# A change to a kernel

A Trainium2 kernel in raw Bass for eight cores. Each change is traced through the code before it is run; then its result is given, and at the end why.

## The inputs

From the reference program:

~~~python
D_MODEL = 1024
BATCH = 16
SEQ = 2048
DEPTH = 1
HEAD_DIM = 64
ATTN_HEADS = 8
ATTN_WIDTH = ATTN_HEADS * HEAD_DIM
ROPE_DIM = HEAD_DIM // 4
ROPE_THETA = 500000.0
DILATED_PATTERNS = ((128, 1), (512, 4), (2048, 16))
HG_HEADS = 4
HG_EXPAND = 128
HG_VDIM = 128
HG_KDIM = HG_HEADS * HG_EXPAND
HG_WIDTH = HG_HEADS * HG_VDIM
HG_CHUNK = 64
MIX_WIDTH = ATTN_WIDTH + HG_WIDTH
IN_SIZES = (ATTN_WIDTH, ATTN_WIDTH, ATTN_WIDTH, HG_KDIM, HG_KDIM, HG_WIDTH, HG_WIDTH)
IN_COLS = sum(IN_SIZES)
D_FF = 2816
EPS = 1e-6
NEG_INF = -1e30
def setup_inputs(seed: int = 0) -> dict:
    key = jax.random.key(seed)
    ks = jax.random.split(key, 20)
    f32 = jnp.float32
    def nrm(k, shape, fan_in):
        return jax.random.normal(k, shape, f32) * (fan_in ** -0.5)
    def gain(k, shape):
        return 1.0 + 0.02 * jax.random.normal(k, shape, f32)
    return {
        'x': jax.random.normal(ks[0], (BATCH, SEQ, D_MODEL), f32),
        'ffn1_norm': gain(ks[1], (DEPTH, D_MODEL)),
        'ffn1_w1': nrm(ks[2], (DEPTH, D_MODEL, D_FF), D_MODEL),
        'ffn1_w3': nrm(ks[3], (DEPTH, D_MODEL, D_FF), D_MODEL),
        'ffn1_w2': nrm(ks[4], (DEPTH, D_FF, D_MODEL), D_FF),
        'mix_norm': gain(ks[5], (DEPTH, D_MODEL)),
        'w_in': nrm(ks[6], (DEPTH, D_MODEL, IN_COLS), D_MODEL),
        'q_norm': gain(ks[7], (DEPTH, HEAD_DIM)),
        'k_norm': gain(ks[8], (DEPTH, HEAD_DIM)),
        'hg_lb_logits': 0.1 * jax.random.normal(ks[9], (DEPTH + 1, HG_KDIM), f32),
        'hg_out_norm': gain(ks[10], (DEPTH, HG_VDIM)),
        'w_out': nrm(ks[11], (DEPTH, MIX_WIDTH, D_MODEL), MIX_WIDTH),
        'ffn2_norm': gain(ks[12], (DEPTH, D_MODEL)),
        'ffn2_w1': nrm(ks[13], (DEPTH, D_MODEL, D_FF), D_MODEL),
        'ffn2_w3': nrm(ks[14], (DEPTH, D_MODEL, D_FF), D_MODEL),
        'ffn2_w2': nrm(ks[15], (DEPTH, D_FF, D_MODEL), D_FF),
    }
~~~

## The kernel

This version passes the check below. Parts that the changes do not touch are left out, as marked.

~~~python
import numpy as np
import ml_dtypes
from collections import deque
from contextlib import ExitStack
import concourse.bass as bass
import concourse.mybir as mybir
from concourse.bass_utils import run_bass_kernel_spmd
F32 = mybir.dt.float32
BF16 = mybir.dt.bfloat16
AF = mybir.ActivationFunctionType
ALU = mybir.AluOpType
AX = mybir.AxisListType
# ... lines 13 to 19 left out
FILL = {"qk": 2, "att": 1, "ig": 0, "hg": 5, "gap": 4}
# ... lines 21 to 26 left out
SEMS = (
# ... lines 28 to 34 left out
    "d_wqkv", "q_mm", "q_va", "q_sq", "q_dv", "q_e", "q_rs", "q_tp", "q_qe", "q_ke", "v_one", "s_v", "d_v1", "d_v2",
    "s_mm", "a_exp", "a_msk", "pv", "o_e", "o_o", "s_den", "d_r8", "o_rc", "s_r8", "d_rb", "o_n0", "o_nm", "s_mx_0", "s_mx_1",
    "d_wi", "d_wg", "ig_mm", "ig_a", "ig_d", "d_wf", "d_wq", "hf_mm", "hq_mm", "h_t", "m_h", "h_af", "h_bt", "h_z", "h_P", "h_S",
    "h_R", "h_kk", "h_kd", "h_qd", "hk_tp", "h_kc", "h_at", "h_am", "h_st", "h_ch", "h_sb", "h_po", "h_sq", "h_e", "h_rs",
    "h_on", "h_ot", "h_oe", "s_ot",
# ... lines 40 to 45 left out
        self.sem = sem
        self.seen = {}
    def wait_ge(self, name, v):
        if v > self.seen.get(name, 0):
            self.e.wait_ge(self.sem[name], v)
            self.seen[name] = v
# ... lines 52 to 80 left out
GROUPS = attention_groups()
NSTEP = len(GROUPS)
NPV = NSTEP - 4
LAST = [max(k for k in range(NSTEP) if GROUPS[k][0] == b) for b in range(4)]
class Plan:
# ... lines 86 to 104 left out
    def group(self, bank=None):
        if bank is None:
            bank = min((b for b in range(3) if self.free_at[b] is not None), key=lambda b: self.free_at[b])
# ... lines 108 to 116 left out
        for p in range(passes):
            for c in range(NFC):
                out.append((kind, c, kind == 0 and s == 0 and p == 0))
    return out
def sequence_2():
    out = []
    for kind, s in ((0, 0), (0, 1), (1, 0), (1, 1)):
        for c in range(4):
            for d in range(8):
                out.append((kind, s, c, d if c % 2 == 0 else 7 - d))
    return out
def loads_2():
    loads, use, last, there, seen = [], [], {}, [], set()
    for g, (kind, s, c, d) in enumerate(GROUP2):
        mine = []
        for half in range(2):
            b = (kind, d, half)
            hit = [n for n in there if loads[n][0] == b]
            if hit:
                n = hit[0]
                there.remove(n)
            else:
                n = len(loads)
                old = there.pop(0) if len(there) == R2 else None
                loads.append((b, kind == 0 and b not in seen, n if old is None else loads[old][2], old))
                seen.add(b)
            there.append(n)
            last[n] = g
            mine.append(n)
        use.append(mine)
    return loads, use, last
SEQ13 = sequence_13()
GROUP2 = sequence_2()
LOAD2, USE2, LAST2 = loads_2()
KIND2 = min(n for n in range(len(LOAD2)) if LOAD2[n][0][0] == 1)
class Walk:
    def __init__(self, C, eng):
        self.C = C
        self.e = eng
        self.q = Queue(eng, C.sem)
        self.pl = Plan()
    def enter(self, conds):
        for name, v in conds:
            self.q.wait_ge(name, v)
    def setup(self): pass
    def tables(self): pass
    def wo_convert(self): pass
    def convert(self, n): pass
    def w13_load(self, n): pass
    def w13_keep(self, n): pass
    def w2_load(self, m): pass
    def w2_keep(self, m): pass
    def h1(self, u, j, bank, need, n, th): pass
    def h3(self, u, b1, j, bank, need, n, c, th): pass
    def xr_load(self, g): pass
    def w2(self, g, bank, need, th, part): pass
    def w2_out(self, g, j, bank): pass
    def x_load(self, it): pass
    def rs_load(self, it): pass
    def square(self, job, k, src, ready, quick, free): pass
    def xo_done(self): pass
    def sums(self, job, j, bank, free): pass
    def spread(self, job): pass
    def rs_store(self, job): pass
    def scale(self, it): pass
    def wqkv_load(self, s, a): pass
    def v_ones(self, s): pass
    def qkv(self, s, a, dt): pass
    def qk_dve(self, s, a, dt): pass
    def qk_turn(self, s, a, dt, free): pass
    def v_store(self, s, a): pass
    def v_load(self, s, a): pass
# ... lines 189 to 194 stand in the diff
    def chunk_mul(self, s, a, b): pass
    def ig_load(self, s, i): pass
    def ig(self, s, tt): pass
    def wf_load(self, s, h): pass
    def wq_load(self, s, h): pass
    def hg_init(self, s): pass
    def hg_f(self, s, b): pass
    def hg_gates(self, s, b): pass
    def hg_q(self, s, b): pass
    def hg_keys(self, s, b): pass
    def hg_kt(self, s, b): pass
    def hg_att(self, s, b): pass
    def hg_state(self, s, b): pass
    def hg_chain(self, s, b): pass
    def hg_po(self, s, b): pass
# ... lines 210 to 215 stand in the diff
    def wo(self, s, c, d): pass
    def finish(self): pass
def new_job(E, acc):
    E.pl.jobs += 1
    E.pl.acc_of[E.pl.jobs - 1] = acc
    return E.pl.jobs - 1
def squares(E, job, k, src, ready):
    pl = E.pl
    acc = pl.acc_of[job]
    free = None
    if k == 0:
        old = pl.last_on.get(acc)
        if old is not None:
            for f in list(pl.fins):
                if f[1] == old:
                    finish(E, f)
            free = pl.fin_mm[old]
        pl.last_on[acc] = job
    quick = ready is None and src["first"] is not None
    E.square(job, k, src, ready, quick, free)
    pl.sq += 1
    if k > 0 and quick:
        pl.ad0 += 1
    elif k > 0:
        pl.ad += 1
    pl.acc[job] = ("n_a0", pl.ad0) if quick else ("n_ad", pl.ad)
def finish(E, f):
    pl = E.pl
    pl.fins.remove(f)
    finish_sum(E, f[1])
    if f[2] is not None:
        push_scale(E, *f[2])
def finish_sum(E, job):
    pl = E.pl
    k = pl.complete()
    pl.fin_at[job] = pl.fin
    if pl.own_bank:
        E.sums(job, k, 3, pl.b3)
        pl.ev += 1
        pl.b3 = [("f_ev", pl.ev)]
    else:
        bank, need = pl.group()
        E.sums(job, k, bank, [("f_ev", need)])
        pl.ev += 1
        pl.free_at[bank] = pl.ev
    pl.fin += 1
    pl.fin_mm[job] = k + 1
    if job >= 2:
        pl.stores.append([3, job])
def push_squares(E, c, job, first=None):
    for k in range(8):
        E.pl.items.append({"what": "sq", "x": "x", "c": c, "k": k, "job": job, "first": None if first is None else 8 * first + k})
    if first is not None:
        E.pl.items.append({"what": "fin", "job": job})
def push_scale(E, src, c, job, gain, kind, at, waits=(), first=None):
    pl = E.pl
    n = pl.bc
    pl.bc += 1
    for k in range(8):
        pl.items.append({"what": "sc", "x": src, "c": c, "k": k, "job": job, "gain": gain, "dst": (kind, at), "n": n, "waits": waits,
                         "first": None if first is None else 8 * first + k})
def tick(E, force=False):
    pl = E.pl
    pl.ticks += 1
    if pl.items:
        it = pl.items[0]
        ready = it["what"] == "fin" or it["first"] is not None or ("i" in it and (force or pl.ticks >= it["asked"] + RXT))
        if ready:
            pl.items.popleft()
            if it["what"] == "fin":
                finish_sum(E, it["job"])
                E.spread(it["job"])
            elif it["what"] == "sq":
                squares(E, it["job"], it["k"], it, None)
                if it["first"] is None:
# ... lines 291 to 294 left out
            else:
                E.scale(it)
                pl.sc += 1
                if it["first"] is None:
# ... lines 299 to 307 left out
    for it in pl.items:
        if it["what"] == "fin" or pl.held == RXT:
            break
        if it["first"] is None and "i" not in it:
# ... lines 312 to 320 left out
def sums_due(E, step=1):
# ... lines 322 to 342 left out
def w2_ahead(E, upto=len(LOAD2)):
    pl = E.pl
    while pl.l2 < min(upto, pl.w2_lim) and (LOAD2[pl.l2][3] is None or LOAD2[pl.l2][3] in pl.free2):
# ... lines 346 to 435 left out
                E.w2_out(g, done, bank)
                pl.ev += 1
                pl.free_at[bank] = pl.ev
                _, _, c, d = GROUP2[g]
                pl.xs[4 * s + c, d] = ("s_xr_%d" % (g % RX), 16 * (g // RX + 1))
                if kind == 0:
                    squares(E, job, k, E.C.xr[g % RX], ("f_ev", pl.ev))
                    pl.xr_sq[g] = pl.sq
                if g + 2 < g_end:
                    E.xr_load(g + 2)
                if k == 7 and kind == 0:
                    pl.fins.append([3, job, ("xs", c, job, 1, "hTm", c) if s == 0 and c >= 2 else None])
                    pl.sjob[4 * s + c] = job
                yield
def fill(E, n):
    pl = E.pl
    for _ in range(n):
        if pl.stream is None:
            return
        try:
            next(pl.stream)
        except StopIteration:
            pl.stream = None
            return
        pl.pieces += 1
        pl.left -= 1
        if pl.converting and pl.pieces % 3 == 0 and pl.nconv < NFC + 16:
            E.convert(pl.nconv)
            pl.nconv += 1
        sums_due(E)
        if pl.pieces % 2 == 0 or len(pl.items) > 2:
            tick(E)
def fill_all(E):
    while E.pl.stream is not None:
        fill(E, 1)
def chain_step(E):
    pl = E.pl
    for item in list(pl.chain):
        age, s, a, b = item
        if age == 2:
            E.chunk_r8(s, a, b)
        elif age == 4:
            E.chunk_rc(s, a, b)
        elif age == 5:
            E.chunk_rb(s, a, b)
        elif age == 7:
            E.chunk_mul(s, a, b)
            pl.chain.remove(item)
            continue
        item[0] += 1
def mixing(E, s):
    pl = E.pl
    for a in range(4):
        for dt in range(9):
            if dt < 8:
                while dt // 2 + 4 * s not in pl.hTm:
                    if (pl.fins or pl.stores) and pl.stream is not None:
                        fill(E, 1)
                    else:
                        sums_due(E)
                    tick(E, True)
                E.qkv(s, a, dt)
            fill(E, 1 if FILL["qk"] else 0)
            if dt < 8:
                E.qk_dve(s, a, dt)
            fill(E, FILL["qk"] - 1 if FILL["qk"] else 0)
            if dt >= 1:
                E.qk_turn(s, a, dt - 1, pl.b3)
                pl.b3 = [("q_ke", (s * 4 + a) * 8 + dt)]
            chain_step(E)
        E.v_store(s, a)
        if a < 3:
# ... lines 508 to 513 stand in the diff
            if k == 4:
# ... lines 515 to 527 stand in the diff
    fill(E, FILL["gap"])
    E.enter([("o_nm", 16 * (s + 1)), ("pv", 4 * NPV * (s + 1)), ("s_mx_0", 16 * 8 * (s + 1)), ("s_mx_1", 16 * 8 * (s + 1))])
    E.enter(pl.b3)
    pl.own_bank = False
    E.wf_load(s, 0)
    E.wq_load(s, 0)
    for tt in range(16):
        E.ig(s, tt)
        fill(E, FILL["ig"])
    E.enter([("ig_a", 32 * (s + 1)), ("ig_d", 16 * (s + 1))])
    E.hg_init(s)
    E.hg_f(s, 0)
    fill(E, 1)
    E.hg_gates(s, 0)
    E.hg_q(s, 0)
    fill(E, 1)
    E.hg_keys(s, 0)
    E.hg_kt(s, 0)
    fill(E, 1)
    n = FILL["hg"]
    pl.converting = s == 0
    for b in range(17):
        if b < 16:
            E.hg_att(s, b)
            E.hg_state(s, b)
        if b < 15:
            E.hg_f(s, b + 1)
            if b in (2, 6, 10):
                E.wf_load(s, b // 4 + 1)
        if b >= 1:
            E.hg_on(s, b - 1)
        if b == 15:
            E.wo_load(s, 1)
        fill(E, n - 5 if n else 0)
        if b < 16:
            E.hg_chain(s, b)
        if b == 15:
            E.mt_load(s, 1)
        fill(E, 1 if n else 0)
        if b >= 1:
            E.hg_ot(s, b - 1)
# ... lines 569 to 574 stand in the diff
                E.wq_load(s, b // 4 + 1)
        if b < 16:
            E.hg_po(s, b)
        if b < 15:
            E.hg_keys(s, b + 1)
        if b < 16:
            E.hg_sq(s, b)
        if b == 15:
            for i in range(4):
                E.xo_load(32 * s + i)
        fill(E, 2 if n else 0)
        if b < 15:
            E.hg_kt(s, b + 1)
        if b == 14:
            E.wo_load(s, 0)
            E.mt_load(s, 0)
        fill(E, 1 if n else 0)
    pl.converting = False
    while pl.left > 24:
        fill(E, 1)
    w13_ahead(E, pl.lag13 + R13)
    pl.own_bank, pl.b3 = True, [("h_oe", 16 * (s + 1))]
    for i in range(4, 6):
        E.xo_load(32 * s + i)
    if s == 0:
        push_scale(E, "xs", 4, pl.sjob[4], 1, "hTm", 4, [("hf_mm", 16), ("hq_mm", 16)])
    job = None
    for i in range(32):
        x, c, d = 32 * s + i, i // 8, i % 8
        if d == 0:
            job = new_job(E, 1 + c % 2)
        E.wo(s, c, d)
        pl.xs[4 * s + c, d] = ("s_xo_%d" % (x % RXO), 16 * (x // RXO + 1))
        squares(E, job, d, E.C.xo[x % RXO], ("wo_ev", x + 1))
        pl.xo_sq[x] = pl.sq
        if d == 7 and c + 2 < 4:
            E.mt_load(s, c + 2)
        if i + 6 < 32:
            E.xo_load(x + 6)
        if d == 7:
            pl.wjob[4 * s + c] = job
            pl.fins.append([4, job, ("xs", 4 * s + c, job, 2, "hT", c, [("f_mm", pl.mm)]) if c < (1 if s == 0 else 2) else None])
        if s == 0 and i == 24:
            push_scale(E, "xs", 5, pl.sjob[5], 1, "hTm", 5, [("wo_mm", 24)])
        if pl.stream is not None:
            fill(E, 1)
        else:
            sums_due(E)
        tick(E)
    fill_all(E)
    if s == 0:
        push_scale(E, "xs", 6, pl.sjob[6], 1, "hTm", 6, [("wo_mm", 32)])
        push_scale(E, "xs", 7, pl.sjob[7], 1, "hTm", 7,
                   [("wo_ev", 32), ("n_sq", pl.sq)] + [("s_xo_%d" % k, 64) for k in range(RXO)])
    else:
        E.xo_done()
def program(E):
    pl = E.pl
    pl.xjob, pl.sjob, pl.wjob, pl.xr_sq, pl.xo_sq = {}, {}, {}, {}, {}
    E.setup()
    w13_ahead(E, R13 - 1)
    for c in range(2):
        pl.xjob[c] = new_job(E, c)
        push_squares(E, c, pl.xjob[c], c)
        push_scale(E, "x", c, pl.xjob[c], 0, "hT", c, (), c)
    def next_first(kind, s, nh, nxt):
        def after(p):
            free = [("f_mm", pl.mm)]
            if (p + 1) * nh < 4:
                for i in range(nh):
                    c = 4 * s + (p + 1) * nh + i
                    push_scale(E, "x" if kind == 0 else "xs", c, pl.xjob[c] if kind == 0 else pl.wjob[c], 0 if kind == 0 else 2, "hT", i, free)
            elif nxt is not None:
# ... lines 648 to 658 left out
    fill(E, 7)
# ... lines 660 to 665 left out
class Tensor(Walk):
    def h1(self, u, j, bank, need, n, th):
        C, q, e = self.C, self.q, self.e
# ... lines 669 to 675 left out
        C, q, e = self.C, self.q, self.e
# ... lines 677 to 681 left out
        C, q, e = self.C, self.q, self.e
# ... lines 683 to 690 left out
        C, q, e = self.C, self.q, self.e
# ... lines 692 to 699 left out
        C, q, e = self.C, self.q, self.e
# ... lines 701 to 703 left out
    def qkv(self, s, a, dt):
        C, q, e = self.C, self.q, self.e
        N = (s * 4 + a) * 8 + dt
        q.wait_ge("d_wqkv", 16 * (s * 4 + a + 1))
        if dt < 2:
            q.wait_ge("a_exp", 2 * NSTEP * (s * 4 + a))
            q.wait_ge("o_e", 4 * (s * 4 + a))
            q.wait_ge("o_o", 4 * (s * 4 + a))
# ... lines 712 to 721 left out
        C, q, e = self.C, self.q, self.e
# ... lines 723 to 730 left out
    def scores(self, s, a, k):
        C, q, e = self.C, self.q, self.e
        P = s * 4 + a
# ... lines 734 to 745 left out
    def values(self, s, a, k):
        if k < 4:
            return
        C, q, e = self.C, self.q, self.e
        P = s * 4 + a
        b, tiles, pvs, m = GROUPS[k]
        V = P * NPV + k - 4
        q.wait_ge("o_e", 4 * P + b)
        q.wait_ge("o_o", 4 * P + b)
        q.wait_ge("d_v1" if pvs[0][0] == 1 else "q_va", 16 * (P + 1) if pvs[0][0] == 1 else 8 * (P + 1))
        q.wait_ge("a_msk", 2 * (NSTEP * P + k) + 2)
        for n, (ten, tile, c0, w, cols, first) in enumerate(pvs):
            for h in range(2):
                ins = e.matmul(C.ps[:, 6 + h, cols], lhsT=C.Vaug[ten][:, tile, 64 * h:64 * h + 128], rhs=C.pt[h][V % 3][:, c0:c0 + w],
                               start=first, stop=False, skip_group_check=True)
        if k in LAST:
            q.wait_ge("d_v2", 16 * (P + 1))
            for r in range(16):
                for h in range(2):
                    ins = e.matmul(C.ps[:, 6 + h, r:r + 497:16], lhsT=C.Vaug[2][:, r, 64 * h:64 * h + 128],
# ... lines 766 to 768 left out
        C, q, e = self.C, self.q, self.e
# ... lines 770 to 782 left out
    def hg_f(self, s, b):
        C, q, e = self.C, self.q, self.e
        B, h = 16 * s + b, b // 4
        q.wait_ge("d_wf", 16 * (4 * s + h + 1))
        q.wait_ge("h_kc", B)
        if b >= 3:
            q.wait_ge("h_oe", B - 2)
# ... lines 790 to 794 left out
        C, q, e = self.C, self.q, self.e
        B, h = 16 * s + b, b // 4
# ... lines 797 to 802 left out
    def hg_kt(self, s, b):
        C, q, e = self.C, self.q, self.e
        B = 16 * s + b
        q.wait_ge("h_kk", B + 1)
        if b >= 2:
            q.wait_ge("h_oe", B - 1)
# ... lines 809 to 812 left out
        C, q, e = self.C, self.q, self.e
        B = 16 * s + b
# ... lines 815 to 820 left out
        C, q, e = self.C, self.q, self.e
        B, h = 16 * s + b, b // 4
# ... lines 823 to 830 left out
        C, q, e = self.C, self.q, self.e
        B, h = 16 * s + b, b // 4
# ... lines 833 to 847 left out
    def hg_ot(self, s, b):
        C, q, e = self.C, self.q, self.e
        B = 16 * s + b
        q.wait_ge("h_on", 4 * (B + 1))
        q.wait_ge("h_t", min(B + 3, 16 * (s + 1)))
        q.wait_ge("h_kc", min(B + 2, 16 * (s + 1)))
        for i in range(4):
            ins = e.transpose(out=C.psb[3][:, i, :], in_=C.on[:, i, :], identity=C.ident)
        ins.then_inc(C.sem["h_ot"], 1)
    def wo(self, s, c, d):
        C, q, e = self.C, self.q, self.e
# ... lines 859 to 862 left out
        q.wait_ge("h_oe", 16 * (s + 1))
# ... lines 864 to 867 left out
        ins.then_inc(C.sem["wo_mm"], 1)
class Scalar(Walk):
    def tables(self):
        C, q, e = self.C, self.q, self.e
        q.wait_ge("c_v", 1)
        e.activation(out=C.lbt[:, 0:4], in_=C.lbt[:, 0:4], func=AF.Tanh, scale=0.5).then_inc(C.sem["c_a"], 1)
    def h1(self, u, j, bank, need, n, th):
        C, q, e = self.C, self.q, self.e
        q.wait_ge("f_ev", self.pl.tu.get(u - 2, 0))
        q.wait_ge("f_mm", j + 1)
        e.activation(out=C.ft[u % 2][:, :], in_=C.ps[:, bank, :], func=AF.Tanh, scale=0.5).then_inc(C.sem["f_tanh"], 1)
    def square(self, job, k, src, ready, quick, free):
        C, q, e, pl = self.C, self.q, self.e, self.pl
        if ready is None:
            q.wait_ge(*C.x_there(src))
            src = C.x_tile(src)
        else:
            q.wait_ge(*ready)
        if k == 0:
            dst = C.acc[pl.acc_of[job]]
            if free is not None:
                q.wait_ge("f_mm", free)
        elif quick:
            dst = C.sqb[pl.ad0 % 2]
            q.wait_ge("n_a0", pl.ad0 - 1)
        else:
            dst = C.sqb[pl.ad % 2]
            q.wait_ge("n_a0", pl.ad0)
            q.wait_ge("n_ad", pl.ad - 1)
        e.activation(out=dst[:, :], in_=src[:, :], func=AF.Square, scale=1.0 / 32.0).then_inc(C.sem["n_sq"], 1)
    def qkv(self, s, a, dt):
        C, q, e = self.C, self.q, self.e
        P = s * 4 + a
        N = P * 8 + dt
        q.wait_ge("v_one", s + 1)
        q.wait_ge("pv", NPV * P)
        q.wait_ge("d_v2", 16 * P)
        q.wait_ge("d_v1", 16 * P)
        q.wait_ge("q_mm", 2 * N + 2)
        b0 = 4 + 2 * (dt % 2)
        e.copy(out=C.Vaug[0].rearrange("p t (k d) -> p t k d", d=64)[:, 2 * dt:2 * dt + 2, 0:3:2, :],
               in_=C.ps[:, b0:b0 + 2, 256:384].rearrange("p t (k d) -> p t k d", d=64)).then_inc(C.sem["q_va"], 1)
        q.wait_ge("q_dv", 7 * (N - 1) + 1)
        e.activation(out=C.sq[:, :, :], in_=C.ps[:, b0:b0 + 2, 0:256], func=AF.Square, scale=0.125).then_inc(C.sem["q_sq"], 1)
    def qk_turn(self, s, a, dt, free):
        C, q, e = self.C, self.q, self.e
        P = s * 4 + a
        N = P * 8 + dt
        q.wait_ge("c_v", 6)
        q.wait_ge("s_mm", 2 * NSTEP * P)
        q.wait_ge("q_tp", N + 1)
        e.activation(out=C.qT[:, dt * 256:(dt + 1) * 256].rearrange("p (a b) -> p a b", b=128), in_=C.psb[3][:, 0:2, :], func=AF.Identity,
                     scale=C.gqk[:, 0:1]).then_inc(C.sem["q_qe"], 1)
        e.copy(out=C.kT[:, dt * 256:(dt + 1) * 256].rearrange("p (a b) -> p a b", b=128), in_=C.psb[3][:, 2:4, :]).then_inc(C.sem["q_ke"], 1)
    def scores(self, s, a, k):
        C, q, e = self.C, self.q, self.e
        P = s * 4 + a
        K = NSTEP * P + k
        w = sum(t[4] for t in GROUPS[k][1])
        for h in range(2):
            q.wait_ge("s_mm", 2 * K + 1 + h)
            if k < 4:
                q.wait_ge("pv", NPV * P)
                dst = C.P3[:, h, 4 * k:4 * k + 4, :].rearrange("p r t -> p (r t)")
            else:
                V = P * NPV + k - 4
                q.wait_ge("pv", V - 2)
                dst = C.pt[h][V % 3][:, 0:w]
            e.activation(out=dst, in_=C.ps[:, 4 + h, 0:w], func=AF.Exp, scale=0.125).then_inc(C.sem["a_exp"], 1)
    def chunk_out(self, s, a, b):
        C, q, e = self.C, self.q, self.e
        P = s * 4 + a
        X = 4 * P + b
# ... lines 941 to 946 stand in the diff
        q.wait_ge("ig_mm", m + 1)
        e.copy(out=C.vtm[:, tt, :], in_=C.ps[:, 3 + (2 * tt) % 5, :]).then_inc(C.sem["ig_a"], 1)
        q.wait_ge("ig_mm", m + 2)
        q.wait_ge("ig_d", 16 * s + tt - 1)
        e.activation(out=C.tg[tt % 2][:, :], in_=C.ps[:, 3 + (2 * tt + 1) % 5, :], func=AF.Tanh, scale=0.5).then_inc(C.sem["ig_a"], 1)
    def hg_f(self, s, b):
        C, q, e = self.C, self.q, self.e
        B = 16 * s + b
        q.wait_ge("hf_mm", B + 1)
        q.wait_ge("h_kk", B)
        e.activation(out=C.t[:, :], in_=C.ps[:, 3, :], func=AF.Tanh, scale=0.5).then_inc(C.sem["h_t"], 1)
    def hg_kt(self, s, b):
        C, q, e = self.C, self.q, self.e
        B = 16 * s + b
        q.wait_ge("hk_tp", B + 1)
        q.wait_ge("h_st", 8 * (B - 1))
        e.copy(out=C.kktm[b % 2][:, :, :], in_=C.psb[3][:, 0:4, :]).then_inc(C.sem["h_kc"], 1)
    def hg_chain(self, s, b):
        C, q, e = self.C, self.q, self.e
        B = 16 * s + b
        q.wait_ge("h_ch", 8 * (B + 1))
        q.wait_ge("h_po", B)
        e.copy(out=C.Sbf[b % 2][:, :, :], in_=C.Sf[:, 1:9, :]).then_inc(C.sem["h_sb"], 1)
    def hg_sq(self, s, b):
        C, q, e = self.C, self.q, self.e
        B = 16 * s + b
        q.wait_ge("h_po", B + 1)
        q.wait_ge("h_rs", B - 1)
        q.wait_ge("h_sq", 4 * B)
        for i in range(4):
            e.activation(out=C.junk[:, i * 128:(i + 1) * 128], in_=C.ps[:, 7, i * 128:(i + 1) * 128], func=AF.Square, scale=2.0 / 128.0 ** 0.5,
                         accum_out=C.ss4[b % 2][:, i:i + 1]).then_inc(C.sem["h_sq"], 1)
    def hg_ot(self, s, b):
        C, q, e = self.C, self.q, self.e
        B = 16 * s + b
        q.wait_ge("h_ot", B + 1)
# ... lines 983 to 988 stand in the diff
        q.wait_ge("d_cf", 16)
        q.wait_ge("d_cg", 16)
        e.tensor_tensor(out=C.lbt[:, 0:4], in0=C.cf[:, LBL:LBL + 4], in1=C.cf[:, LBL + 4:LBL + 8], op=ALU.subtract).then_inc(C.sem["c_v"], 1)
        g16 = C.cf[:, G16:G16 + 64].unsqueeze(1).to_broadcast([128, 16, 64])
        for at in (COS, SIN):
            tab = C.cf[:, at:at + 1024].rearrange("p (t g) -> p t g", g=64)
            e.tensor_tensor(out=tab, in0=tab, in1=g16, op=ALU.mult).then_inc(C.sem["c_v"], 1)
        e.tensor_tensor(out=C.gqk[:, 0:1], in0=C.cf[:, GQ:GQ + 1], in1=C.cf[:, GK:GK + 1], op=ALU.mult).then_inc(C.sem["c_v"], 1)
        q.wait_ge("c_a", 1)
        e.tensor_scalar(out=C.lbt[:, 4:8], in0=C.lbt[:, 0:4], scalar1=0.25, scalar2=0.75, op0=ALU.mult, op1=ALU.add).then_inc(C.sem["c_v"], 1)
        e.tensor_scalar(out=C.lbt[:, 8:12], in0=C.lbt[:, 0:4], scalar1=-0.25, scalar2=0.25, op0=ALU.mult, op1=ALU.add).then_inc(C.sem["c_v"], 1)
        e.tensor_scalar(out=C.lbt[:, 12:16], in0=C.lbt[:, 0:4], scalar1=0.25, scalar2=-0.25, op0=ALU.mult, op1=ALU.add).then_inc(C.sem["c_v"], 1)
    def h3(self, u, b1, j, bank, need, n, c, th):
        C, q, e, pl = self.C, self.q, self.e, self.pl
        q.wait_ge("f_tanh", u + 1)
        q.wait_ge("f_mm", j + 1)
        e.scalar_tensor_tensor(out=C.ft[u % 2][:, :], in0=C.ft[u % 2][:, :], scalar=1.0, in1=C.ps[:, bank, :], op0=ALU.add,
                               op1=ALU.mult).then_inc(C.sem["f_ev"], 1)
        q.wait_ge("f_ev", pl.ev + 1)
        e.tensor_tensor(out=C.gT[th][:, c, :], in0=C.ft[u % 2][:, :], in1=C.ps[:, b1, :], op=ALU.mult).then_inc(C.sem["f_ev"], 1)
    def w2_out(self, g, j, bank):
        C, q, e = self.C, self.q, self.e
        q.wait_ge("f_mm", j + 1)
        xr = C.xr[g % RX][:, :]
        if g < 16:
            q.wait_ge("s_xr_%d" % (g % RX), 16 * (g // RX))
            q.wait_ge("n_sq", self.pl.xr_sq.get(g - RX, 0))
            x = C.x0[8 * GROUP2[g][2] + GROUP2[g][3]][:, :]
        else:
            q.wait_ge(*C.loadxr[g])
            x = xr
        e.scalar_tensor_tensor(out=xr, in0=C.ps[:, bank, :], scalar=0.25, in1=x, op0=ALU.mult, op1=ALU.add).then_inc(C.sem["f_ev"], 1)
    def sums(self, job, j, bank, free):
        C, q, e = self.C, self.q, self.e
        q.wait_ge("f_mm", j + 1)
        n = self.pl.fin_at[job]
        if n >= 2:
            q.wait_ge("n_dg", 2)
            q.wait_ge("s_rs_%d" % (n % 2), 16 * (n // 2 - 1))
        e.tensor_scalar(out=C.rv[n % 2][:, :], in0=C.ps[:, bank, 0:4], scalar1=EPS, scalar2=None, op0=ALU.add).then_inc(C.sem["f_ev"], 1)
    def square(self, job, k, src, ready, quick, free):
        if not quick or k == 0:
            return
        C, q, e, pl = self.C, self.q, self.e, self.pl
        q.wait_ge("n_sq", pl.sq + 1)
        q.wait_ge("n_a0", pl.ad0)
        acc = C.acc[pl.acc_of[job]][:, :]
        e.tensor_tensor(out=acc, in0=acc, in1=C.sqb[pl.ad0 % 2][:, :], op=ALU.add).then_inc(C.sem["n_a0"], 1)
    def spread(self, job):
        C, q, e = self.C, self.q, self.e
        q.wait_ge("d_cb", 16)
        q.wait_ge("n_rs", job + 1)
        q.wait_ge("n_bc", job)
        e.tensor_tensor(out=C.rsb[0].rearrange("p (a b) -> p a b", b=128), in0=C.ident.unsqueeze(1).to_broadcast([128, 4, 128]),
                        in1=C.rv[job].unsqueeze(2).to_broadcast([128, 4, 128]), op=ALU.mult).then_inc(C.sem["n_dg"], 1)
    def xo_done(self):
        for k in range(RXO):
            self.q.wait_ge("s_xo_%d" % k, 128)
        self.q.wait_ge("n_sq", self.pl.sq)
    def scale(self, it):
        C, q, e = self.C, self.q, self.e
        kind, at = it["dst"]
        for name, v in it["waits"]:
            q.wait_ge(name, v)
        q.wait_ge("d_cf", 16)
        if it["first"] is None:
            q.wait_ge("d_rs_%d" % (it["n"] % 2), 16 * (it["n"] // 2))
            rs = C.rsb[it["n"] % 2][:, :]
        else:
            q.wait_ge("n_bc", it["job"] + 1)
            rs = C.ps[:, 4 + it["job"], :]
        q.wait_ge(*C.x_there(it))
# ... lines 1061 to 1065 left out
    def v_ones(self, s):
        C, q, e = self.C, self.q, self.e
        e.memset(C.Vaug[0][:, :, 64:128], 1.0).then_inc(C.sem["v_one"], 1)
    def qk_dve(self, s, a, dt):
        C, q, e = self.C, self.q, self.e
# ... lines 1071 to 1075 left out
        e.tensor_reduce(out=C.ss8[N % 2][:, :], in_=C.sq.rearrange("p t (g d) -> p (t g) d", d=64), axis=AX.X, op=ALU.add).then_inc(C.sem["q_dv"], 1)
# ... lines 1077 to 1090 left out
    def scores(self, s, a, k):
        C, q, e = self.C, self.q, self.e
        P = s * 4 + a
# ... lines 1094 to 1107 left out
    def chunk_out(self, s, a, b):
        C, q, e = self.C, self.q, self.e
        P = s * 4 + a
        X = 4 * P + b
        q.wait_ge("pv", NPV * P + LAST[b] - 3)
        q.wait_ge("o_nm", X - 1)
        e.tensor_copy(out=C.EO[X % 2][:, 1, :], in_=C.ps[:, 7, :]).then_inc(C.sem["o_o"], 1)
    def chunk_rc(self, s, a, b):
        C, q, e = self.C, self.q, self.e
        X = 4 * (4 * s + a) + b
        q.wait_ge("d_r8", 16 * (X + 1))
        e.reciprocal(out=C.r8[:, :, :], in_=C.r8[:, :, :]).then_inc(C.sem["o_rc"], 1)
    def ig(self, s, tt):
        C, q, e = self.C, self.q, self.e
# ... lines 1122 to 1125 left out
        C, q, e = self.C, self.q, self.e
# ... lines 1127 to 1132 left out
        C, q, e = self.C, self.q, self.e
        B, h = 16 * s + b, b // 4
# ... lines 1135 to 1148 left out
        C, q, e = self.C, self.q, self.e
        B, h = 16 * s + b, b // 4
# ... lines 1151 to 1166 left out
        C, q, e = self.C, self.q, self.e
        B = 16 * s + b
# ... lines 1169 to 1173 left out
        C, q, e = self.C, self.q, self.e
        B = 16 * s + b
# ... lines 1176 to 1186 left out
        C, q, e = self.C, self.q, self.e
        B, h = 16 * s + b, b // 4
# ... lines 1189 to 1194 left out
        C, q, e = self.C, self.q, self.e
# ... lines 1196 to 1200 left out
class Gpsimd(Walk):
    last = ("c_p", 3)
    def setup(self):
        C, q, e = self.C, self.q, self.e
# ... lines 1205 to 1212 left out
        C, q, e = self.C, self.q, self.e
# ... lines 1214 to 1220 left out
    def w2_load(self, m):
# ... lines 1222 to 1224 left out
        C, q, e = self.C, self.q, self.e
        if old is not None:
# ... lines 1227 to 1231 left out
        C, q, e, pl = self.C, self.q, self.e, self.pl
# ... lines 1233 to 1240 left out
        C, q, e = self.C, self.q, self.e
# ... lines 1242 to 1247 left out
    def wqkv_load(self, s, a):
        C, q, e = self.C, self.q, self.e
        P = 4 * s + a
# ... lines 1251 to 1255 left out
        C, q, e = self.C, self.q, self.e
# ... lines 1257 to 1264 left out
    def chunk_mul(self, s, a, b):
        C, q, e = self.C, self.q, self.e
        X = 4 * (4 * s + a) + b
        q.wait_ge("d_rb", 32 * (X + 1))
        q.wait_ge("s_mx_%d" % (X % 2), 16 * (X // 2))
        q.wait_ge(*self.last)
        e.tensor_tensor(out=C.nrm[X % 2][0:64, :], in0=C.EO[X % 2][0:64, 0, :], in1=C.Rb[0:64, :], op=ALU.mult).then_inc(C.sem["o_n0"], 1)
        q.wait_ge("o_n0", X + 1)
        e.tensor_tensor(out=C.nrm[X % 2][64:128, :], in0=C.EO[X % 2][64:128, 1, :], in1=C.Rb[64:128, :], op=ALU.mult).then_inc(C.sem["o_nm"], 1)
        self.last = ("o_nm", X + 1)
    def ig_load(self, s, i):
        C, q, e = self.C, self.q, self.e
# ... lines 1277 to 1283 left out
        C, q, e = self.C, self.q, self.e
# ... lines 1285 to 1287 left out
        C, q, e = self.C, self.q, self.e
# ... lines 1289 to 1291 left out
        C, q, e = self.C, self.q, self.e
        B = 16 * s + b
# ... lines 1294 to 1301 left out
        C, e = self.C, self.e
# ... lines 1303 to 1305 left out
        C, e = self.C, self.e
# ... lines 1307 to 1311 left out
class Sync(Walk):
    def setup(self):
        C, e = self.C, self.e
# ... lines 1315 to 1321 left out
        C, e = self.C, self.e
        e.dma_start(out=C.cf[:, COS:NCF], in_=C.cf_d[:, COS:NCF]).then_inc(C.sem["d_cg"], 16)
    def w13_load(self, n):
        kind, c, first = SEQ13[n]
        if first:
            return
        C, q, e = self.C, self.q, self.e
        if kind == 0:
            n0 = self.pl.st13[(kind, c)]
            q.wait_ge("s_w13_%d" % (n0 % R13), C.keep13[n0])
        else:
            q.wait_ge("c_b", 16 * (NFC + 16))
        q.wait_ge("f_mm", self.pl.free13[n - R13])
        if SEQ13[n - R13][2]:
            q.wait_ge("s_w13_%d" % (n % R13), C.keep13[n - R13])
        e.dma_start(out=C.w13[n % R13][:, :, :, :], in_=C.w13_b[kind][c]).then_inc(C.sem["d_w13_%d" % (n % R13)], 16)
    def w13_keep(self, n):
        C, q, e = self.C, self.q, self.e
        kind, c, first = SEQ13[n]
        q.wait_ge(*C.load13[n])
        e.dma_start(out=C.w13_b[kind][c], in_=C.w13[n % R13][:, :, :, :]).then_inc(C.sem["s_w13_%d" % (n % R13)], 16)
    def w2_load(self, m):
        (kind, d, half), first, slot, old = LOAD2[m]
        if first:
            return
        C, q, e = self.C, self.q, self.e
        if kind == 0:
            m0 = self.pl.st2[kind, d, half]
            q.wait_ge("s_w2_%d" % LOAD2[m0][2], C.keep2[m0])
        else:
            q.wait_ge("c_b", 16 * (NFC + 16))
        q.wait_ge(*self.pl.free2[old])
        if LOAD2[old][1]:
            q.wait_ge("s_w2_%d" % slot, C.keep2[old])
        e.dma_start(out=C.w2s[slot][:, :, :], in_=C.w2_b[kind][d, half]).then_inc(C.sem["d_w2_%d" % slot], 16)
    def w2_keep(self, m):
        C, q, e = self.C, self.q, self.e
        (kind, d, half), first, slot, old = LOAD2[m]
        q.wait_ge(*C.load2[m])
        e.dma_start(out=C.w2_b[kind][d, half], in_=C.w2s[slot][:, :, :]).then_inc(C.sem["s_w2_%d" % slot], 16)
    def xr_load(self, g):
        C, q, e, pl = self.C, self.q, self.e, self.pl
        kind, s, c, d = GROUP2[g]
        if g < 16:
            return
        q.wait_ge("s_xr_%d" % (g % RX), 16 * (g // RX))
        q.wait_ge("n_sq", pl.xr_sq.get(g - RX, 0))
        if kind == 1:
            q.wait_ge(*pl.xs[4 * s + c, d])
        v = C.x_v if kind == 0 else C.xs_v
        e.dma_start(out=C.xr[g % RX][:, :], in_=v[4 * s + c, d]).then_inc(C.sem["d_xr_%d" % (g % RX)], 16)
    def w2_out(self, g, j, bank):
        C, q, e = self.C, self.q, self.e
        kind, s, c, d = GROUP2[g]
        q.wait_ge("f_ev", self.pl.ev + 1)
        v = C.out_v if kind == 1 else C.xs_v
        e.dma_start(out=v[4 * s + c, d], in_=C.xr[g % RX][:, :]).then_inc(C.sem["s_xr_%d" % (g % RX)], 16)
    def x_load(self, it):
        C, q, e = self.C, self.q, self.e
        i = it["i"]
        if i >= RXT:
            q.wait_ge(*self.pl.x_free[i - RXT])
        if it["x"] == "xs":
            q.wait_ge(*self.pl.xs[it["c"], it["k"]])
        v = C.x_v if it["x"] == "x" else C.xs_v
        e.dma_start(out=C.xt[i % RXT][:, :], in_=v[it["c"], it["k"]]).then_inc(C.sem["d_xt_%d" % (i % RXT)], 16)
    def rs_store(self, job):
        C, q, e = self.C, self.q, self.e
        n = self.pl.fin_at[job]
        q.wait_ge("n_rs", n + 1)
        e.dma_start(out=C.rsd[job:job + 1, :].rearrange("o (p c) -> p (o c)", c=4), in_=C.rv[n % 2][:, :]).then_inc(C.sem["s_rs_%d" % (n % 2)], 16)
    def rs_load(self, it):
        C, q, e, pl = self.C, self.q, self.e, self.pl
        n, at = it["n"], pl.fin_at[it["job"]]
        q.wait_ge("s_rs_%d" % (at % 2), 16 * (at // 2))
# ... lines 1397 to 1409 stand in the diff
        q.wait_ge("s_v", 16 * (P + 1))
        q.wait_ge("pv", NPV * P)
# ... lines 1412 to 1424 stand in the diff
        q.wait_ge("s_den", 32 * (X + 1))
        q.wait_ge("s_r8", 16 * X)
        e.dma_start(out=C.r8[:, :, :], in_=C.den[X % 2].rearrange("h (p a) -> p h a", a=4)).then_inc(C.sem["d_r8"], 16)
    def chunk_rc(self, s, a, b):
        C, q, e = self.C, self.q, self.e
        X = 4 * (4 * s + a) + b
        q.wait_ge("o_rc", X + 1)
        e.dma_start(out=C.rden[X % 2].rearrange("h (p a) -> p h a", a=4), in_=C.r8[:, :, :]).then_inc(C.sem["s_r8"], 16)
    def chunk_rb(self, s, a, b):
        C, q, e = self.C, self.q, self.e
        X = 4 * (4 * s + a) + b
        q.wait_ge("s_r8", 16 * (X + 1))
        q.wait_ge("o_nm", X)
        for h in range(2):
            e.dma_start(out=C.Rb[64 * h:64 * h + 64, :], in_=C.rden[X % 2][h:h + 1, :].to_broadcast([64, 512])).then_inc(C.sem["d_rb"], 16)
    def chunk_mul(self, s, a, b):
        C, q, e = self.C, self.q, self.e
# ... lines 1442 to 1452 stand in the diff
        q.wait_ge("h_qd", 16 * (s + 1))
        q.wait_ge("hk_tp", 16 * (s + 1))
        q.wait_ge("h_st", 8 * (16 * s + 15))
        q.wait_ge("h_po", 16 * s + 15)
        e.dma_start(out=C.wo[dh][:, :, :], in_=C.wout_b[dh]).then_inc(C.sem["d_wo_%d" % dh], 16)
    def mt_load(self, s, c):
        C, q, e = self.C, self.q, self.e
        n = 4 * s + c
        q.wait_ge("hf_mm", 16 * (s + 1))
        q.wait_ge("hq_mm", 16 * (s + 1))
        q.wait_ge("s_mx_0", 128 * (s + 1))
        q.wait_ge("s_mx_1", 128 * (s + 1))
        q.wait_ge("s_ot", 16 * (16 * s + 13 + c))
        if c >= 2:
            q.wait_ge("wo_mm", 32 * s + 8 * (c - 1))
        e.dma_start(out=C.mt[n % 2][:, :, :], in_=C.mixed[s, c]).then_inc(
            C.sem["d_mt_%d" % (n % 2)], 16)
    def xo_load(self, x):
        C, q, e = self.C, self.q, self.e
        s, c, d = x // 32, x // 8, x % 8
        if x % RXO < 4:
            q.wait_ge("hf_mm", 16 * (s + 1))
            q.wait_ge("hq_mm", 16 * (s + 1))
        else:
            q.wait_ge("h_oe", 16 * (s + 1))
        q.wait_ge("s_xo_%d" % (x % RXO), 16 * (x // RXO))
        q.wait_ge("n_sq", self.pl.xo_sq.get(x - RXO, 0))
        q.wait_ge(*self.pl.xs[c, d])
        e.dma_start(out=C.xo[x % RXO][:, :], in_=C.xs_v[c, d]).then_inc(C.sem["d_xo_%d" % (x % RXO)], 16)
    def wo(self, s, c, d):
        C, q, e = self.C, self.q, self.e
        x = 32 * s + 8 * c + d
        q.wait_ge("wo_ev", x + 1)
        e.dma_start(out=C.xs_v[4 * s + c, d], in_=C.xo[x % RXO][:, :]).then_inc(C.sem["s_xo_%d" % (x % RXO)], 16)
    def finish(self):
        q = self.q
        G = self.pl.g
        for k in range(RX):
            q.wait_ge("s_xr_%d" % k, 16 * len(range(k, G, RX)))
def counts(names):
    count, out = {}, {}
    for n, name in enumerate(names):
        if name is not None:
            count[name] = count.get(name, 0) + 16
            out[n] = (name, count[name])
    return out
def build():
    nc = bass.Bass("TRN2", target_bir_lowering=False)
    def din(name, shape, dt=F32):
        return nc.dram_tensor(name, shape, dt, kind="ExternalInput").ap()
    def scratch(name, shape, dt):
        return nc.dram_tensor(name, shape, dt, kind="Internal").ap()
    C = Store()
    C.x_v = din("x", [8, 8, 128, 512])
    C.out_v = nc.dram_tensor("out", [8, 8, 128, 512], F32, kind="ExternalOutput").ap()
    C.w13_d = [din("w13_%d" % i, [NFC, 128, 2, 8, 128]) for i in range(2)]
    C.w2_d = [din("w2_%d" % i, [8, 2, 128, 11, 128]) for i in range(2)]
    C.wqkv_d = din("wqkv", [4, 128, 8, 384])
    C.wi_d = din("wi", [128, 8, 512])
    C.wg_d = din("wg", [128, 8, 512])
    C.wfq_d = din("wfq", [4, 2, 128, 8, 128])
    C.wout_d = din("wout", [128, 8, 1024])
    C.cf_d = din("cf", [128, NCF])
    C.cb_d = din("cb", [128, NCB], BF16)
    C.xs_v = scratch("xs", [8, 8, 128, 512], F32)
    C.rsd = scratch("rsd", [24, 512], F32)
    C.w13_b = [scratch("w13b_%d" % i, [NFC, 128, 2, 8, 128], BF16) for i in range(2)]
    C.w2_b = [scratch("w2b_%d" % i, [8, 2, 128, 11, 128], BF16) for i in range(2)]
    C.wout_b = scratch("woutb", [2, 128, 8, 512], BF16)
    C.vsc = scratch("vsc", [S, 192], BF16)
    C.mixed = scratch("mixed", [2, 4, 128, 8, 512], BF16)
    den, rden = scratch("den", [2, 2, 512], F32), scratch("rden", [2, 2, 512], F32)
    C.den, C.rden = [den[i] for i in range(2)], [rden[i] for i in range(2)]
    C.keep13 = {n: v for n, (_, v) in counts(["s%d" % (n % R13) if first else None for n, (_, _, first) in enumerate(SEQ13)]).items()}
    C.keep2 = {n: v for n, (_, v) in counts(["s%d" % slot if first else None for _, first, slot, _ in LOAD2]).items()}
    C.load13 = counts([("c_w13_%d" if first else "d_w13_%d") % (n % R13) for n, (_, _, first) in enumerate(SEQ13)])
    C.loadxr = counts([None if g < 16 else "d_xr_%d" % (g % RX) for g in range(len(GROUP2))])
    C.load2 = counts([("c_w2_%d" if first else "d_w2_%d") % slot for _, first, slot, _ in LOAD2])
    with ExitStack() as st:
        sb = lambda name, shape, dt: st.enter_context(nc.sbuf_tensor(name, shape, dt))
        C.cf = sb("cf_sb", [128, NCF], F32)
        C.cb = sb("cb_sb", [128, NCB], BF16)
        small = sb("small", [128, 34], F32)
        C.mh, C.rv, C.ones = small[:, 0:8], [small[:, 8 + 4 * i:12 + 4 * i] for i in range(2)], small[:, 16:17]
        C.gqk, C.lbt = small[:, 17:18], small[:, 18:34]
        C.acc = [sb("acc%d" % i, [128, 512], F32) for i in range(3)]
        C.sqb = [sb("sqb%d" % i, [128, 512], F32) for i in range(2)]
        C.rsb = [sb("rsb%d" % i, [128, 512], F32) for i in range(2)]
        C.w13 = [sb("w13s%d" % i, [128, 2, 8, 128], BF16) for i in range(R13)]
        C.w2s = [sb("w2s%d" % i, [128, 11, 128], BF16) for i in range(R2)]
        hT0 = sb("hT0", [128, 8, 512], BF16)
        gT0 = sb("gT0", [128, NFC, 512], BF16)
        C.xr = [sb("xr%d" % i, [128, 512], F32) for i in range(RX)]
        C.ft = [sb("ft%d" % i, [128, 512], F32) for i in range(2)]
        C.xt = [sb("xt%d" % i, [128, 512], F32) for i in range(RXT)]
        hTm = sb("hTm", [128, 4 * 8 * 512], BF16)
        C.hTm = hTm.rearrange("p (c k t) -> p c k t", k=8, t=512)
        stage = sb("stage", [128, STAGE // 2], BF16)
        C.ps = st.enter_context(nc.psum_tensor("ps", [128, 8, 512], F32))
        C.psb = [C.ps[:, i, :].bitcast(BF16).rearrange("p (k t) -> p k t", t=128) for i in range(8)]
        C.sem = {n: st.enter_context(nc.semaphore(n)) for n in SEMS}
# ... lines 1554 to 1567 left out
        C.hT, C.gT = [hT0, hT1], [gT0, gT1]
        C.x0 = [carve(7168 + i * 2048, [128, 512], F32)[0] for i in range(16)]
        C.x_tile = lambda it: C.xt[it["i"] % RXT] if it["first"] is None else C.x0[it["first"]]
        C.x_there = lambda it: (("d_xt_%d" % (it["i"] % RXT), 16 * (it["i"] // RXT + 1)) if it["first"] is None
                                else ("d_x1", 128) if it["first"] >= 8 else ("d_x0" if it["first"] < 4 else "d_x2", 64))
        C.wqkv, o = carve(0, [128, 8, 384], BF16)
        C.sq, o = carve(o, [128, 2, 256], F32)
        C.rA, o = carve(o, [128, 8, 16], F32)
        C.rB, o = carve(o, [128, 8, 16], F32)
        C.r16, o = carve(o, [128, 8, 16], F32)
        C.rA, C.rB, C.r16 = [v.rearrange("p (t g) d -> p t g d", g=4) for v in (C.rA, C.rB, C.r16)]
        C.qr = [None, None]
        C.ss8, C.rs8 = [None, None], [None, None]
# ... lines 1581 to 1586 left out
        C.Vaug = [None] * 3
        for i in range(3):
            C.Vaug[i], o = carve(o, [128, 16, 192], BF16)
        C.qT, o = carve(o, [128, 2048], BF16)
        C.kT, o = carve(o, [128, 2048], BF16)
        C.P3, o = carve(o, [128, 2, 16 * 128], BF16)
        C.P3 = C.P3.rearrange("p h (r t) -> p h r t", t=128)
        C.pt = [[None] * 3, [None] * 3]
# ... lines 1595 to 1597 left out
        C.EO = [None, None]
        for i in range(2):
            C.EO[i], o = carve(o, [128, 2, 512], F32)
        C.Rb, o = carve(o, [128, 512], F32)
        C.nrm = [None, None]
        for i in range(2):
            C.nrm[i], o = carve(o, [128, 512], BF16)
        C.r8, o = carve(o, [128, 2, 4], F32)
        C.wi, o = carve(0, [128, 8, 512], BF16)
        C.wg, o = carve(o, [128, 8, 512], BF16)
        C.t, o = carve(0, [128, 512], F32)
        C.A, o = carve(o, [128, 513], F32)
        C.Suf, o = carve(o, [128, 513], F32)
        C.en, o = carve(o, [128, 513], F32)
        C.bt, o = carve(o, [128, 512], F32)
        C.kk, o = carve(o, [128, 512], BF16)
        C.kktm, C.qd, C.Sbf, C.attm, C.ss4, C.rs4 = [[None, None] for _ in range(6)]
        C.kktm[0], o = carve(o, [128, 4, 128], BF16)
# ... lines 1616 to 1631 left out
        C.oT, o = carve(o, [128, 512], BF16)
# ... lines 1633 to 1730 left out
~~~

## The check

Each version is built for the chip and then run in the instruction-level simulator with its race detector on. The run must end, and the outputs must be finite and agree with the reference within bounds. A version can fail by a data race, a semaphore race, a deadlock, NaN or inf, wrong values, a read of memory that it has not written, or a refusal by the build. The simulator fills memory that was never written with NaN and refuses most reads of bytes that still belong to an earlier tile.

## Change 1, to the kernel above

~~~diff
--- before.py
+++ after.py
@@ -189,6 +189,7 @@
     def scores(self, s, a, k): pass
     def values(self, s, a, k): pass
     def chunk_out(self, s, a, b): pass
+    def den_store(self, s, a, b): pass
     def chunk_r8(self, s, a, b): pass
     def chunk_rc(self, s, a, b): pass
     def chunk_rb(self, s, a, b): pass
@@ -210,6 +211,7 @@
     def hg_sq(self, s, b): pass
     def hg_on(self, s, b): pass
     def hg_ot(self, s, b): pass
+    def ot_store(self, s, b): pass
     def wo_load(self, s, dh): pass
     def mt_load(self, s, c): pass
     def xo_load(self, x): pass
@@ -508,6 +510,7 @@
             E.wqkv_load(s, a + 1)
         if s == 1 and a == 0:
             E.enter([("n_sq", pl.sq)] + [("s_xo_%d" % k, 64) for k in range(RXO)])
+        late = None
         for k in range(NSTEP + 1):
             if k < NSTEP:
                 E.scores(s, a, k)
@@ -515,13 +518,19 @@
                 E.v_load(s, a)
             if a == 3 and k in (6, 12):
                 E.ig_load(s, k // 6 - 1)
-            fill(E, FILL["att"])
+            fill(E, 1)
+            if late is not None:
+                E.den_store(*late)
+                late = None
+            fill(E, FILL["att"] - 1)
             chain_step(E)
             if k >= 1:
                 E.values(s, a, k - 1)
                 if k - 1 in LAST:
                     E.chunk_out(s, a, LAST.index(k - 1))
+                    late = (s, a, LAST.index(k - 1))
                     pl.chain.append([1, s, a, LAST.index(k - 1)])
+    E.den_store(*late)
     while pl.chain:
         fill(E, 1)
         chain_step(E)
@@ -569,6 +578,8 @@
         if b < 15:
             E.hg_gates(s, b + 1)
         fill(E, 1 if n else 0)
+        if b >= 1:
+            E.ot_store(s, b - 1)
         if b < 15:
             E.hg_q(s, b + 1)
             if b in (2, 6, 10):
@@ -941,6 +952,13 @@
         q.wait_ge("pv", NPV * P + LAST[b] - 3)
         q.wait_ge("o_nm", X - 1)
         e.copy(out=C.EO[X % 2][:, 0, :], in_=C.ps[:, 6, :]).then_inc(C.sem["o_e"], 1)
+    def den_store(self, s, a, b):
+        C, q, e = self.C, self.q, self.e
+        X = 4 * (4 * s + a) + b
+        q.wait_ge("o_e", X + 1)
+        e.dma_start(out=C.den[X % 2][0:1, :], in_=C.EO[X % 2][64:65, 0, :]).then_inc(C.sem["s_den"], 16)
+        q.wait_ge("o_o", X + 1)
+        e.dma_start(out=C.den[X % 2][1:2, :], in_=C.EO[X % 2][0:1, 1, :]).then_inc(C.sem["s_den"], 16)
     def ig(self, s, tt):
         C, q, e = self.C, self.q, self.e
         m = 32 * s + 2 * tt
@@ -983,6 +1001,18 @@
         q.wait_ge("s_ot", 16 * B)
         e.activation(out=C.oT[:, :].rearrange("p (a b) -> p a b", b=128), in_=C.psb[3][:, 0:4, :], func=AF.Identity,
                      scale=C.gout[:, 0:1]).then_inc(C.sem["h_oe"], 1)
+    def ot_store(self, s, b):
+        C, q, e = self.C, self.q, self.e
+        B = 16 * s + b
+        q.wait_ge("h_oe", B + 1)
+        e.dma_start(out=C.mixed[s, b % 4][:, 4 + b // 4, :], in_=C.oT[:, :]).then_inc(C.sem["s_ot"], 16)
+    def v_store(self, s, a):
+        C, q, e = self.C, self.q, self.e
+        P = 4 * s + a
+        q.wait_ge("q_va", 8 * (P + 1))
+        q.wait_ge("d_v1", 16 * P)
+        q.wait_ge("d_v2", 16 * P)
+        e.dma_start(out=C.vsc.rearrange("(t p) c -> p t c", p=128), in_=C.Vaug[0][:, :, :]).then_inc(C.sem["s_v"], 16)
 class Vector(Walk):
     def tables(self):
         C, q, e = self.C, self.q, self.e
@@ -1397,13 +1427,6 @@
         q.wait_ge("n_bc", 2)
         q.wait_ge("n_sc", pl.b_free[n - 2])
         e.dma_start(out=C.rsb[n % 2][:, :], in_=C.rsd[it["job"]:it["job"] + 1, :].to_broadcast([128, 512])).then_inc(C.sem["d_rs_%d" % (n % 2)], 16)
-    def v_store(self, s, a):
-        C, q, e = self.C, self.q, self.e
-        P = 4 * s + a
-        q.wait_ge("q_va", 8 * (P + 1))
-        q.wait_ge("d_v1", 16 * P)
-        q.wait_ge("d_v2", 16 * P)
-        e.dma_start(out=C.vsc.rearrange("(t p) c -> p t c", p=128), in_=C.Vaug[0][:, :, :]).then_inc(C.sem["s_v"], 16)
     def v_load(self, s, a):
         C, q, e = self.C, self.q, self.e
         P = 4 * s + a
@@ -1412,13 +1435,6 @@
         e.dma_start(out=C.Vaug[1].rearrange("p (j r) c -> p j (r c)", r=4),
                     in_=C.vsc.rearrange("(j p r) c -> p j (r c)", p=128, r=4)).then_inc(C.sem["d_v1"], 16)
         e.dma_start(out=C.Vaug[2].rearrange("p r c -> p (r c)"), in_=C.vsc.rearrange("(p r) c -> p (r c)", r=16)).then_inc(C.sem["d_v2"], 16)
-    def chunk_out(self, s, a, b):
-        C, q, e = self.C, self.q, self.e
-        X = 4 * (4 * s + a) + b
-        q.wait_ge("o_e", X + 1)
-        e.dma_start(out=C.den[X % 2][0:1, :], in_=C.EO[X % 2][64:65, 0, :]).then_inc(C.sem["s_den"], 16)
-        q.wait_ge("o_o", X + 1)
-        e.dma_start(out=C.den[X % 2][1:2, :], in_=C.EO[X % 2][0:1, 1, :]).then_inc(C.sem["s_den"], 16)
     def chunk_r8(self, s, a, b):
         C, q, e = self.C, self.q, self.e
         X = 4 * (4 * s + a) + b
@@ -1442,11 +1458,6 @@
         X = 4 * (4 * s + a) + b
         q.wait_ge("o_nm", X + 1)
         e.dma_start(out=C.mixed[s, b][:, a, :], in_=C.nrm[X % 2][:, :]).then_inc(C.sem["s_mx_%d" % (X % 2)], 16)
-    def hg_ot(self, s, b):
-        C, q, e = self.C, self.q, self.e
-        B = 16 * s + b
-        q.wait_ge("h_oe", B + 1)
-        e.dma_start(out=C.mixed[s, b % 4][:, 4 + b // 4, :], in_=C.oT[:, :]).then_inc(C.sem["s_ot"], 16)
     def wo_load(self, s, dh):
         C, q, e = self.C, self.q, self.e
         q.wait_ge("c_wo", 32)
~~~

### Trace

1. The diff, hunk by hunk.
 - `Walk` gains empty `den_store` and `ot_store`.
 - `mixing`: `late` is set when a chunk ends, and `den_store(*late)` runs one trip later, after `fill(E, 1)`. The last one runs after the loop. `FILL["att"]` is 1, so the second fill is `fill(E, 0)`.
 - The hg loop calls `ot_store(s, b - 1)` after a fill.
 - `Scalar` gains `den_store` (`EO` to `den`, two DMAs on `s_den`), `ot_store` (`oT` to `mixed`, `s_ot`) and `v_store` (`Vaug[0]` to `vsc`, `s_v`).
 - `Sync` loses `v_store`, `chunk_out` and `hg_ot`, the same transfers.

2. Legality. `EO` and `den` are F32; `oT`, `mixed`, `Vaug` and `vsc` are BF16. Nothing casts or accumulates. The Trainium skill's DMA page gives ACT the same hardware descriptor path as SP, so the moved DMAs are legal there.

3. `v_store` on ACT. It waits `q_va` 8*(P+1), `d_v1` 16*P and `d_v2` 16*P. For P=0 the last two are 0; for P=1 they are 16, so the loads of P=0 have finished reading `vsc`. The ones columns come from `v_ones`, and ACT's `qkv` waits `v_one` s+1. The next overwrite of `Vaug[0]`, in ACT's `qkv` for P+1, waits `d_v1` 16*(P+1), and Sync's load waited `s_v` 16*(P+1) first. Can two increments of `s_v` be in flight together? No: the `d_v1` wait puts store P+1 after load P, which followed the `s_v` wait.

4. `ot_store`. ACT's `hg_ot` waits `s_ot` 16*B before writing `oT`; then `ot_store` waits `h_oe` B+1. B=0: wait 0, write, store. B=7: wait 112, so store 6 has landed. B=15: wait 240. One store is in flight at a time, and `mt_load` waits 16*(16*s+13+c), which is store 12+c. That count has a single meaning. The call comes after `hg_ot(b - 1)` in the trip, and at b=16 it covers 15.

5. Waits that left Sync: `q_va`, `d_v1`, `d_v2`, `o_e`, `o_o`, `h_oe`. `mt_load` still names `s_ot`, and `xo_load` of slots 4 and up still names `h_oe`. `wo_load` names `h_qd`, `hk_tp`, `h_st`, `h_po`; whether its region overlaps something that only the old `h_oe` wait protected rests on carve lines left out. No fault is shown there.

6. `den_store`, memory. Does store X overwrite `den[X % 2]` while `chunk_r8` of X-2 reads it? ACT's `chunk_out` waits `o_nm` X-1, that is `chunk_mul` of X-2, which waited `d_rb` 32*(X-1), behind `s_r8`, behind `o_rc`, behind `d_r8`. The read is over. `EO[X % 2]` is rewritten by chunk X+2 after `o_nm` X+1, which lies behind `s_den` of X through the same chain. Both are ordered.

7. `den_store`, the semaphore. Sync's `chunk_r8` waits `s_den` 32*(X+1) and takes it to mean that both stores of X have landed. What keeps the first store of X+1 from adding to `s_den` before then? Formerly Sync did: it issued `chunk_out` of X+1 after `chunk_r8` of X, whose wait had passed. The stores are now on ACT, which never waits on `s_den` or `d_r8`.

8. ACT's waits before the first store of X+1: `o_e` X+2 (its own copy), whose copy waited `pv` for the chunk's last group and `o_nm` X. `o_nm` X is `chunk_mul` of X-1, one chunk too early: it says `d_rb` of X-1 is in, and on Sync `chunk_rb` of X-1 does not depend on `s_den` of X.

9. Is there an indirect path through Vector? `chunk_rc` of X waits `d_r8` 16*(X+1), behind `s_den`. Let chunk X end at group L. `chunk_out` falls in trip L+1, and the chain entry, appended at age 1 after that trip's `chain_step`, reaches age 2 (r8) in trip L+3, age 4 (rc) in L+5, age 5 in L+6, age 7 in L+8. `den_store` X falls in L+2. If chunks are d groups apart, `pv` for chunk X+1 needs `a_msk` of group L+d, emitted no later than trip L+d, before that trip's `chain_step`. If Vector makes those masks, it has passed rc of X only for d of 6 or more.

10. The spacing. `attention_groups` is left out. Four steps are the dilation-16 groups; the other two patterns share the rest. A bank holds 512 scores. With keys of one 128-block per query each pattern costs 512 columns per chunk, so d is 2; with a causal band reaching into the previous block it costs about 1024, so d is 4. Neither reaches 6. This is an inference, as the list is not printed.

11. Take d=4, X=0, L=6. Store 0 is issued in trip 8, r8 of 0 waits `s_den` 32 from trip 9, rc of 0 is in trip 11, and chunk 1 is copied in trip 11 too. Store 1's first DMA is in trip 12 and waits `o_e` 2 only. ACT's copy needs group 10's masks, which Vector makes in trip 10, before rc. So nothing orders this increment with Sync's wait. Its second DMA waits `o_o` 2, and Vector makes that after rc of 0, so that one is safe. The first is enough: 16 from store 0's first, 16 from store 1's first, and the 32 is met without store 0's second.

12. Does the shared ACT queue repair it? The DMA page says completion is not FIFO per issuing engine, and warns that two DMAs in flight on one semaphore can fill each other's count. The neighbouring `s_mx_0`/`s_mx_1` are split by parity for stores that overlap; `s_den` is not. The `fill` pieces may add waits on ACT, but these come from other work: in an `h1` piece the wait is on `f_ev` two units back, and nothing shown ties that wait to rc of X.

13. A deadlock? The ACT waits in `den_store` name ACT's own copy and Vector's copy, both emitted a trip earlier, and neither waits on a later ACT instruction. No cycle appears.

14. Weighing. Memory use of the three moved stores is ordered; `s_v` and `s_ot` have one store in flight. `s_den` lost the order that Sync's own sequence gave it, so the wait for 32*(X+1) can be met by an increment of chunk X+1. The uncertainty is the unprinted group spacing and the unprinted wait lines. The forecast is a semaphore race on `s_den`.

Verdict before the run: it fails with a semaphore race (chance of passing: 23 in 100).

### Result

The version failed with a semaphore race.

~~~text
SemaphoreRace: Activation (I-18071) increments semaphore 181:s_den from 32 to 48 and is not ordered after SP (I-29134)'s wait for it >= 32, which can be met by Activation (I-18041) (incremented it to 16), Activation (I-18043) (incremented it to 32) and also by Activation (I-18043) (incremented it to 32) and this update: on hardware the wait may pass after either.
~~~

## Trying a fix

Step 11 found it: I-18041 and I-18043 are store 0's pair, I-18071 is store 1's first DMA (32 to 48), and I-29134 is SP's `chunk_r8` wait. ACT's `den_store` needs `d_r8` at 16*X, which SP's copy raises only after that wait.

~~~diff
--- before.py
+++ after.py
@@ -956,4 +956,5 @@
         C, q, e = self.C, self.q, self.e
         X = 4 * (4 * s + a) + b
+        q.wait_ge("d_r8", 16 * X)
         q.wait_ge("o_e", X + 1)
         e.dma_start(out=C.den[X % 2][0:1, :], in_=C.EO[X % 2][64:65, 0, :]).then_inc(C.sem["s_den"], 16)
~~~

Store X now follows `d_r8` of X-1, hence SP's wait on `s_den`. The next `d_r8` increment needs store X, so the new wait is unambiguous. With chunks at least two groups apart, `chunk_r8` of X-1 is emitted before `den_store` of X, so no cycle is expected. The remaining risk is a later fault this one hid, such as a region over `oT` that the left-out carve lines would decide. A pass is likely. Chance of passing: 83 in 100.

The patched version deadlocked.

~~~text
DeadlockException: Deadlock detected!
simulate(): machine quiescent with 5 timeline(s) still parked — deadlock:
  Core 0: DVE waits for SP, SP waits for ACT, ACT waits for DVE.
  Core 0: DVE is stuck at I-22303 (EventSemaphore, just before kernel.py:1150): d_r8 (Sem182) is 48 and must be >= 64. SP I-29211 (DMACopy, kernel.py:1444) would add 16, but comes 1 instruction after I-29210, where SP is stuck; 28 more instructions would add to it.
  Core 0: SP is stuck at I-29210 (EventSemaphore, just before kernel.py:1444): s_den (Sem181) is 96 and must be >= 128. ACT I-18252 (DMACopy, kernel.py:960) would add 16, but comes 86 instructions after I-18166, where ACT is stuck; 45 more instructions would add to it.
[cut]
~~~

### A second try, on top of the first

The first patch removed the reported race but left a fault that the race hid; its `d_r8` wait is not in the cycle. `E.den_store(*late)` stands beside `while pl.chain:`, outside `for a in range(4)`, and each new `a` sets `late = None`. So chunk 3 is never stored for a = 0, 1, 2, while its chain entry carries on. Six stores of 32 are lost, leaving 52 DMAs: six gave 96, I-18252 is next, and 52 - 7 is the printed 45. I-18252 is therefore X = 4's first store. SP waits for 128 from X = 3, DVE's `chunk_rc` needs `d_r8` at 64, and ACT, likely already in pass 1's `qkv`, waits for DVE. The message's tail is cut. The repair must store chunk 3 in every pass, before `chunk_r8`; indenting the call does so.

~~~diff
--- before.py
+++ after.py
@@ -531,5 +531,5 @@
                     late = (s, a, LAST.index(k - 1))
                     pl.chain.append([1, s, a, LAST.index(k - 1)])
-    E.den_store(*late)
+        E.den_store(*late)
     while pl.chain:
         fill(E, 1)
~~~

Every pass now stores its last chunk right after its k loop, ahead of the next pass's `chain_step` that issues `chunk_r8`, so all 64 increments exist and the cycle opens. `late` is always set there, because the last trip ends chunk 3. The `d_r8` wait of X = 4 names X = 3's copy, emitted in the second `qkv` step. The remaining risk is a later hidden fault, such as reuse of `oT`'s bytes decided by left-out lines. Chance of passing: 86 in 100.

The patched version passed the check.

The run confirms the two edits together; the indent was not run alone, and the patched version was not run on a chip. They cure both faults and keep all the moved stores on ACT. The `d_r8` wait gives up the overlap of store X with the load of X-1, slightly more order than SP's passed wait alone. The stall inside pass 1's `qkv` remains a guess, and the chunk spacing that the first try assumes rests on the left-out `attention_groups`.

## Why change 1 failed

The rule decides: an increment that could meet the wait in place of one that it counted must be ordered after the wait, or after the increments that the wait counted. The DMA skill page warns of the same for two DMAs in flight on one semaphore. Before, SP issued these stores itself, after its own wait. On a chip `r8` could read a stale row of `den` (not run). Likewise, a consumer carried over to the next pass needs its producer called in each pass.

The trace in hindsight. The forecast was right, by the true cause. Steps 7, 8 and 11 decided it. The result settles that the spacing gives no order here; step 10's spacing was a guess, and step 9's mask engine rested on left-out lines.

False: step 13, "No cycle appears": the last store is skipped for a = 0, 1 and 2, and the first try's run stopped already at X=3. Step 6, "Both are ordered": the `den` read is over by `d_r8`, but the `EO` half rests on `s_den`, whose count did not prove that both rows had landed. Step 14's "Memory use of the three moved stores is ordered" repeats this. Step 1's "The last one runs after the loop" hides that this is the `for a` loop. The patched version has neither fault.

To carry over. When a DMA moves to another engine's queue, find the order that its old queue gave between the waiter and the next increment of the same semaphore, and see what replaces it. Check also which loop a deferred last call is indented under.
